# A change to a kernel

A Trainium2 kernel in Tile. Each change is traced through the code before it is run; then its result is given, and at the end why.

## The inputs

From the reference program:

~~~python
D_MODEL = 1024
BATCH = 1
SEQ = 1024
DEPTH = 1
CHUNK = 64
MIX_WIDTH = D_MODEL
ATTN_WIDTH = MIX_WIDTH // 2
LRU_WIDTH = MIX_WIDTH - ATTN_WIDTH
ATTN_HEAD_DIM = 64
ATTN_HEADS = ATTN_WIDTH // (2 * ATTN_HEAD_DIM)
LRU_BLOCKS = 8
LRU_BLOCK_DIM = LRU_WIDTH // LRU_BLOCKS
CONV_WIDTH = 4
LRU_C = 8.0
Q_BLOCK = 128
IN_COLS = 3 * ATTN_WIDTH + 2 * LRU_WIDTH
PEER_HEADS = 8
PEER_N_KEYS = 128
PEER_N_EXPERTS = PEER_N_KEYS * PEER_N_KEYS
PEER_QUERY_DIM = 256
PEER_HALF = PEER_QUERY_DIM // 2
PEER_TOPK = 16
PEER_BLOCK = 128
EPS = 1e-6
kernel_name = "hybrid_diffattn_rglru_peer"
_drawn_inputs = setup_inputs
def setup_inputs(seed: int = 0) -> dict:
    key = jax.random.key(seed)
    ks = jax.random.split(key, 24)
    f32 = jnp.float32
    L, D = DEPTH, D_MODEL
    nrm = lambda k, shape, s: jax.random.normal(k, shape, f32) * s
    a8 = jax.random.uniform(ks[14], (L, LRU_WIDTH), f32, 0.9, 0.999)
    a = a8 ** (1.0 / LRU_C)
    return {
        "x": jax.random.normal(ks[0], (BATCH, SEQ, D), f32),
        "norm1_g": 1.0 + nrm(ks[1], (L, D), 0.02),
        "w_in": nrm(ks[2], (L, D, IN_COLS), D ** -0.5),
        "lambda_q1": nrm(ks[3], (L, ATTN_HEAD_DIM), 0.1),
        "lambda_k1": nrm(ks[4], (L, ATTN_HEAD_DIM), 0.1),
        "lambda_q2": nrm(ks[5], (L, ATTN_HEAD_DIM), 0.1),
        "lambda_k2": nrm(ks[6], (L, ATTN_HEAD_DIM), 0.1),
        "subln_g": 1.0 + nrm(ks[7], (L, 2 * ATTN_HEAD_DIM), 0.02),
        "conv_w": nrm(ks[8], (L, CONV_WIDTH, LRU_WIDTH), CONV_WIDTH ** -0.5),
        "conv_b": nrm(ks[9], (L, LRU_WIDTH), 0.01),
        "w_rec_gate": nrm(ks[10], (L, LRU_BLOCKS, LRU_BLOCK_DIM, LRU_BLOCK_DIM), LRU_BLOCK_DIM ** -0.5),
        "b_rec_gate": nrm(ks[11], (L, LRU_WIDTH), 0.01),
        "w_in_gate": nrm(ks[12], (L, LRU_BLOCKS, LRU_BLOCK_DIM, LRU_BLOCK_DIM), LRU_BLOCK_DIM ** -0.5),
        "b_in_gate": nrm(ks[13], (L, LRU_WIDTH), 0.01),
        "lru_lambda": jnp.log(a) - jnp.log1p(-a),
        "w_out": nrm(ks[15], (L, MIX_WIDTH, D), MIX_WIDTH ** -0.5),
        "norm2_g": 1.0 + nrm(ks[16], (L, D), 0.02),
        "w_query": nrm(ks[17], (L, D, PEER_HEADS * PEER_QUERY_DIM), D ** -0.5),
        "sub_keys_1": nrm(ks[18], (L, PEER_N_KEYS, PEER_HALF), PEER_HALF ** -0.5),
        "sub_keys_2": nrm(ks[19], (L, PEER_N_KEYS, PEER_HALF), PEER_HALF ** -0.5),
        "expert_down": nrm(ks[20], (L, PEER_N_EXPERTS, D), D ** -0.5),
        "expert_up": nrm(ks[21], (L, PEER_N_EXPERTS, D), (PEER_HEADS * PEER_TOPK) ** -0.5),
        "norm_f_g": 1.0 + nrm(ks[22], (D,), 0.02),
    }
def setup_inputs(seed=0):
    import zlib
    import numpy as np
    out = dict(_drawn_inputs(seed))
    spreads = {}
    factors = {'lambda_q1': 4.082,
     'lambda_k1': 3.011,
     'lambda_q2': 55.874,
     'subln_g': 5.137,
     'conv_b': 2.784,
     'b_rec_gate': 64.0,
     'b_in_gate': 64.0,
     'norm2_g': 8.0,
     'norm_f_g': 7.911}
    for name, (base, spread) in spreads.items():
        noise = np.random.default_rng([zlib.crc32(name.encode()), seed]).standard_normal(out[name].shape)
        drawn = base * np.exp(spread * noise) if base else spread * noise
        out[name] = __import__('jax').numpy.asarray(drawn.astype(out[name].dtype))
    for name, factor in factors.items():
        out[name] = (out[name] * factor).astype(out[name].dtype)
    return out
~~~

## The kernel

This version passes the check below. Parts that the changes do not touch are left out, as marked.

~~~python
import math
from contextlib import ExitStack
import concourse.bass as bass
import concourse.tile as tile
from concourse import mybir
from concourse.masks import make_identity
from concourse._compat import with_exitstack
F32 = mybir.dt.float32
F32R = mybir.dt.float32r
BF = mybir.dt.bfloat16
I32 = mybir.dt.int32
U32 = mybir.dt.uint32
AF = mybir.ActivationFunctionType
ALU = mybir.AluOpType
AX = mybir.AxisListType
PSUM = bass.MemoryType.PSUM
DRAM = bass.MemoryType.DRAM
P = 128
S = 1024
D = 1024
KD = D // P
NT = S // P
HEADS = 4
CH = 64
PH = 8
NK = 128
TOPK = 16
NE = NK * NK
EPS = 1e-6
LAMBDA_INIT = 0.8 - 0.6 * math.exp(-0.0)
LRU_C = 8.0
BIG = -3.0e38
NG = 3
ND = NT - NG
TD = ND * P
SLOTS = PH * TOPK
GRP = 32
EG = 8
EQ = 4
EARLY = 4
# ... lines 41 to 50 stand in the diff
ROW_RUNS = [(0, 1), (1, 2), (2, 3), (3, 4), (4, 5), (5, 8), (8, 16)]
def bcast_rows(ap, n):
    return bass.AP(tensor=ap.tensor, offset=ap.offset, ap=[[0, P], [1, n]])
@with_exitstack
def trunk(
    ctx: ExitStack,
    tc: tile.TileContext,
    x, norm1_g, w_qk, w_v, w_lru, lam4, subln_g, conv_w, conv_b, w_ra, b_ra, w_ri, b_ri,
    lru_lam, w_out, norm2_g, w_query, keys_t, down_t, expert_down, expert_up, norm_f_g, out,
):
    nc = tc.nc
    V, A, G, T = nc.vector, nc.scalar, nc.gpsimd, nc.tensor
    const = ctx.enter_context(tc.tile_pool(name="const", bufs=1))
    dram = ctx.enter_context(tc.tile_pool(name="dram", bufs=1, space=DRAM))
    small = ctx.enter_context(tc.tile_pool(name="small", bufs=3))
    ident = const.tile([P, P], F32, name="ident")
    make_identity(nc, ident)
    ident_b = const.tile([P, P], BF, name="ident_b")
    V.tensor_copy(ident_b, ident)
    h_d = dram.tile([NT, P, D], F32, name="h_d")
    def split(src, hi, lo, eng=None):
        A.copy(hi, src)
        (eng or V).tensor_sub(lo, src, hi.bitcast(F32))
    def rstd_of(ss, n, name):
        w = list(ss.shape)
        v = small.tile(w, F32, name=f"{name}_v")
        y = small.tile(w, F32, name=f"{name}_y")
        t = small.tile(w, F32, name=f"{name}_t")
        r = small.tile(w, F32, name=f"{name}_r")
        V.tensor_scalar(v, ss, 1.0 / n, EPS, op0=ALU.mult, op1=ALU.add)
        A.activation(t, v, AF.Sqrt)
        V.reciprocal(y, t)
        V.tensor_mul(t, y, y)
        V.tensor_mul(t, t, v)
        V.tensor_scalar(t, t, -0.5, 1.5, op0=ALU.mult, op1=ALU.add)
        V.tensor_mul(r, y, t)
        return r
    def mm3(ps, wh, wl, mh, ml, first, last, pin=False):
        t = T.matmul(ps, wh, mh, start=first, stop=False)
        if pin:
            tc.keep_in_program_order(t)
        T.matmul(ps, wh, ml, start=False, stop=False)
        T.matmul(ps, wl, mh, start=False, stop=last)
    def interleave(main, other, per):
        due = 0.0
        for _ in main:
            due += per
            while due >= 1.0 - 1e-6:
                due -= 1.0
                next(other, None)
    res = ctx.enter_context(tc.tile_pool(name="res", bufs=1, side="right"))
    eids = [res.tile([P, SLOTS], I32, name=f"eid{i}") for i in range(NG)]
    gates = [res.tile([P, PH, TOPK], F32, name=f"gate{i}") for i in range(NG)]
    mix_stack = ExitStack()
    mix = mix_stack.enter_context(tc.tile_pool(name="mix", bufs=1))
    bmix = mix.tile([P, 4, S], F32, name="bmix")
    amix = {}
    sg = mix.tile([P, 1], F32, name="sg")
    nlam = mix.tile([P, 1], F32, name="nlam")
    mrow = mix.tile([1, P], BF, name="mrow")
    mcol = mix.tile([1, CH], BF, name="mcol")
    qkv_stack = ExitStack()
    qkv = qkv_stack.enter_context(tc.tile_pool(name="qkv", bufs=1))
    qT = qkv.tile([P, HEADS, S], F32, name="qT")
    kT = qkv.tile([P, HEADS, S], F32, name="kT")
    v_sb = qkv.tile([P, NT, HEADS * P], F32, name="v_sb")
    def attend(tb, at, ps_s, ps_t, ps_o):
        K = (tb + 1) * P
        qs = slice(tb * P, (tb + 1) * P)
        o_sb = at.tile([P, HEADS, P], F32, name="o_sb", bufs=1)
        ss = small.tile([P, HEADS], F32, name="ss_o")
        for hd in range(HEADS):
            es = []
            z = small.tile([P, 2], F32, name="z")
            mx = small.tile([P, 2], F32, name="mx")
            for m in range(2):
                ps = ps_s.tile([P, -(-K // 512) * 512], F32, name="ps")
                rows = slice(m * CH, (m + 1) * CH)
                for c0 in range(0, K, 512):
                    c1 = min(K, c0 + 512)
                    last = c1 == K
                    T.matmul(ps[:, c0:c1], qT[rows, hd, qs], kT[rows, hd, c0:c1],
                             start=True, stop=not last)
                    if last:
                        T.matmul(ps[:, K - CH:K], mrow, mcol, start=False, stop=True)
                V.reduce_max(out=mx[:, m:m + 1], in_=ps[:, :K], axis=AX.X)
                V.tensor_scalar(mx[:, m:m + 1], mx[:, m:m + 1], -(CH ** -0.5), None, op0=ALU.mult)
                e = at.tile([P, K], F32, name=f"e{m}", bufs=2 - m)
                A.activation(e, ps[:, :K], AF.Exp, scale=CH ** -0.5, bias=mx[:, m:m + 1],
                             accum_out=z[:, m:m + 1])
                es.append(e)
            rz = small.tile([P, 2], F32, name="rz")
            V.reciprocal(rz, z)
            rho = small.tile([P, 1], F32, name="rho")
            V.scalar_tensor_tensor(rho, z[:, 0:1], rz[:, 1:2], nlam, op0=ALU.mult, op1=ALU.mult)
            V.scalar_tensor_tensor(es[0], es[1], rho, es[0], op0=ALU.mult, op1=ALU.add)
            pT = at.tile([P, tb + 1, P], F32, name="pT")
            for k0 in range(0, tb + 1, 4):
                k1 = min(tb + 1, k0 + 4)
                pt = ps_t.tile([P, 4, P], F32, name="pt")
                for kb in range(k0, k1):
                    T.transpose(pt[:, kb - k0, :], es[0][:, kb * P:(kb + 1) * P], ident)
                A.copy(pT[:, k0:k1, :], pt[:, :k1 - k0, :])
            po = ps_o.tile([P, 512], F32, name="po")
            for kb in range(tb + 1):
                T.matmul(po[:, :P], pT[:, kb, :], v_sb[:, kb, hd * P:(hd + 1) * P],
                         start=kb == 0, stop=kb == tb)
            A.activation(o_sb[:, hd, :], po[:, :P], AF.Copy, scale=rz[:, 0:1])
            junk = at.tile([P, P], F32, name="junk_o", bufs=1)
            A.activation(junk, o_sb[:, hd, :], AF.Square, accum_out=ss[:, hd:hd + 1])
            if hd < HEADS - 1:
                yield
        r = rstd_of(ss, P, "no")
        V.tensor_tensor(o_sb, o_sb, r[:, :, None].broadcast_to([P, HEADS, P]), op=ALU.mult)
        pt = ps_t.tile([P, 4, P], F32, name="pt")
        for hd in range(HEADS):
            T.transpose(pt[:, hd, :], o_sb[:, hd, :], ident)
        amix[tb] = mix.tile([P, HEADS, P], F32, name="amix", tag="am", bufs=NT)
        A.activation(amix[tb], pt, AF.Copy, scale=sg)
        yield
    def attend_all(blocks, *pools):
        for tb in blocks:
            yield from attend(tb, *pools)
    def project_out(blocks, wo, g2b, op, ps_a, ps_t, put):
        def turn(tb, xt):
            for q in range(2):
                pt = ps_t.tile([P, 4, P], F32, name="pt")
                for j in range(4):
                    t = T.transpose(pt[:, j, :], xt[:, (4 * q + j) * P:(4 * q + j + 1) * P], ident)
                    if j == 0:
                        tc.keep_in_program_order(t)
                put(tb, q, pt)
        last = None
        for tb in blocks:
            h = op.tile([P, D], F32, name="h", bufs=1)
            xt = op.tile([P, D], F32, name="xt2", bufs=2)
            qs = slice(tb * P, (tb + 1) * P)
            nc.sync.dma_start(xt, x[qs, :])
            for c in range(2):
                sl = slice(c * 512, c * 512 + 512)
                po = ps_a.tile([P, 512], F32, name="pa")
# ... lines 192 to 196 left out
            ss = small.tile([P, 1], F32, name="ss2")
# ... lines 198 to 204 left out
            last = tb, xt
# ... lines 206 to 214 left out
    with ExitStack() as ph:
# ... lines 216 to 218 left out
        with tc.tile_pool(name="xn", bufs=2) as xn, \
                tc.tile_pool(name="ps_x", bufs=4, space=PSUM) as ps_x:
            g1b = xn.tile([P, D], F32, name="g1b", bufs=1)
            nc.scalar.dma_start(g1b, bcast_rows(norm1_g, D))
            for tb in range(NT):
# ... lines 224 to 226 left out
                ss = small.tile([P, 1], F32, name="ss1")
# ... lines 228 to 231 left out
                for q in range(2):
                    pt = ps_x.tile([P, 4, P], F32, name="pt")
                    for j in range(4):
                        T.transpose(pt[:, j, :], n[:, (4 * q + j) * P:(4 * q + j + 1) * P], ident)
                    sl = (slice(None), slice(4 * q, 4 * q + 4), slice(tb * P, (tb + 1) * P))
# ... lines 237 to 251 left out
        ps_m = ph.enter_context(tc.tile_pool(name="ps_m", bufs=3, space=PSUM))
        def project(wk, w_ap, evac):
            ps = [ps_m.tile([P, 512], F32, name="pp") for _ in range(2)]
            for kh in range(2):
                raw = wk.tile([P, 4, P], F32, name="wraw")
                nc.sync.dma_start(raw, w_ap[:, 4 * kh:4 * kh + 4, :])
                wh = wk.tile([P, 4, P], F32R, name="wh")
                wl = wk.tile([P, 4, P], F32R, name="wl")
                split(raw, wh, wl)
                for half in range(2):
                    sl = slice(half * 512, half * 512 + 512)
                    for k in range(4):
                        mm3(ps[half], wh[:, k, :], wl[:, k, :], nH[:, 4 * kh + k, sl],
                            nL[:, 4 * kh + k, sl], kh == 0 and k == 0, kh == 1 and k == 3)
            for half in range(2):
                evac(slice(half * 512, half * 512 + 512), ps[half])
        wk = ph.enter_context(tc.tile_pool(name="wkl", bufs=3))
        lr = ph.enter_context(tc.tile_pool(name="lr", bufs=1))
        ps_g = ph.enter_context(tc.tile_pool(name="ps_g", bufs=1, space=PSUM))
# ... lines 271 to 290 left out
        A.activation(u, u, AF.Exp, scale=-1.0)
        V.tensor_scalar(acc, u, 2.0, None, op0=ALU.add)
# ... lines 293 to 301 left out
        V.scalar_tensor_tensor(sp, acc, 2.0, sp, op0=ALU.mult, op1=ALU.add)
        for i, f in enumerate((LRU_C, -LRU_C, -2.0 * LRU_C)):
            V.tensor_scalar(spn[:, i, :], sp, f, None, op0=ALU.mult)
        def lru(cts):
            for ct in cts:
                xr = lr.tile([P, 4 + S], F32, name="xr")
                V.memset(xr[:, 0:4], 0.0)
                project(wk, w_lru[ct], lambda sl, ps: A.copy(xr[:, 4 + sl.start:4 + sl.stop], ps))
                yield
                gg = lr.tile([P, S], F32, name="gg")
                project(wk, w_lru[4 + ct],
                        lambda sl, ps: A.activation(gg[:, sl], ps, AF.Gelu_apprx_tanh))
                halves = []
                for c0, pool, tag in ((0, lr, None), (512, mix, "am")):
                    def half(name):
                        if tag:
                            return pool.tile([P, 512], F32, name=name + "h", tag=tag, bufs=NT)
                        return pool.tile([P, 512], F32, name=name)
                    y = lr.tile([P, 512], F32, name="y", bufs=2)
                    A.activation(y, xr[:, 1 + c0:513 + c0], AF.Identity, scale=cw[:, ct, 0:1],
                                 bias=cb[:, ct:ct + 1])
                    for t in range(1, 4):
                        V.scalar_tensor_tensor(y, xr[:, 1 + t + c0:513 + t + c0],
                                               cw[:, ct, t:t + 1], y, op0=ALU.mult, op1=ALU.add)
                    halves.append((c0, y, half("r"), half("ig"), half("a"), half("e2")))
                for c0, y, r, ig, a, e2 in halves:
                    for dst, w, b in ((r, wra, bra), (ig, wri, bri)):
                        ps = ps_g.tile([P, 512], F32, name="pg")
                        T.matmul(ps, w[:, ct, :], y, start=True, stop=True)
                        A.activation(dst, ps, AF.Sigmoid, bias=b[:, ct:ct + 1])
                for c0, y, r, ig, a, e2 in halves:
                    A.activation(a, r, AF.Exp, scale=spn[:, 1, ct:ct + 1])
                    A.activation(e2, r, AF.Exp, scale=spn[:, 2, ct:ct + 1])
                    A.activation(r, r, AF.Tanh, scale=spn[:, 0, ct:ct + 1])
                    V.scalar_tensor_tensor(e2, e2, 1.0, r, op0=ALU.add, op1=ALU.mult)
                    V.tensor_scalar(e2, e2, 1e-12, None, op0=ALU.max)
                before = 0.0
                for c0, y, r, ig, a, e2 in halves:
                    A.activation(e2, e2, AF.Sqrt)
                    V.tensor_mul(ig, ig, y)
                    V.tensor_mul(ig, ig, e2)
                    V.tensor_tensor_scan(y, a, ig, before, op0=ALU.mult, op1=ALU.add)
# ... lines 344 to 352 stand in the diff
            vT = lr.tile([P, S], F32, name="gg")
            project(wk, w_v[hd], lambda sl, ps: A.copy(vT[:, sl], ps))
            for t0 in range(0, NT, 4):
                pt = ps_m.tile([P, 4, P], F32, name="pp")
# ... lines 357 to 367 stand in the diff
        kt = qp.tile([P, 2, NK], F32, name="kt", bufs=1)
        nc.scalar.dma_start(kt, keys_t.rearrange("s d k -> d s k"))
        for ct in range(2 * PH):
            ps = [ps_m.tile([P, 512], F32, name="pa") for _ in cuts]
            for kh in range(2):
                raw = qp.tile([P, 4, P], F32, name="wraw")
                nc.sync.dma_start(raw, w_query[ct, :, 4 * kh:4 * kh + 4, :])
                wh = qp.tile([P, 4, P], F32R, name="wh")
                wl = qp.tile([P, 4, P], F32R, name="wl")
                split(raw, wh, wl)
                for p, (c0, c1) in zip(ps, cuts):
                    for k in range(4):
                        kk = 4 * kh + k
                        mm3(p[:, :c1 - c0], wh[:, k, :], wl[:, k, :], xH[:, kk, c0:c1],
                            xL[:, kk, c0:c1], kk == 0, kk == KD - 1)
            qt = qp.tile([P, n], F32, name="qt")
            for p, (c0, c1) in zip(ps, cuts):
                A.copy(qt[:, c0:c1], p[:, :c1 - c0])
            s = qp.tile([P, nb, NK], F32, name="s")
            for t0 in range(0, nb, 4):
                t1 = min(nb, t0 + 4)
                pss = ps_s.tile([P, 4, NK], F32, name="pa")
                for t in range(t0, t1):
                    T.matmul(pss[:, t - t0, :], qt[:, t * P:(t + 1) * P], kt[:, ct % 2, :],
                             start=True, stop=True)
                A.copy(s[:, t0:t1, :], pss[:, :t1 - t0, :])
            for t in range(nb):
                largest16(v12[:, t, ct, :], i12[:, t, ct, :], s[:, t, :])
            yield
# ... lines 397 to 402 left out
    th_i = const.tile([P, TOPK, TOPK], BF, name="th_i")
    th_n = const.tile([P, TOPK, TOPK], BF, name="th_n")
    th_j = const.tile([P, TOPK, TOPK], BF, name="th_j")
    for m in range(TOPK):
        V.memset(th_i[:, m, :], float(ROW_S[m]))
        V.memset(th_n[:, m, :], float(ROW_N[m - 1] if m else 0))
        V.memset(th_j[:, m, :], float(m))
    def over_heads(t):
        return t[:, None, :, :].broadcast_to([P, PH, TOPK, TOPK])
# ... lines 412 to 416 left out
    def top_k(v12, i12, tk, k1, k2, gate):
        v1, v2 = v12[:, 0::2, :], v12[:, 1::2, :]
        cand = tk.tile([P, PH, NCAND], F32, name="cand")
        for r0, r1 in ROW_RUNS:
# ... lines 421 to 423 left out
            V.tensor_tensor(o, v1[:, :, r0:r1, None].broadcast_to([P, PH, w, n]),
                            v2[:, :, None, 0:n].broadcast_to([P, PH, w, n]), op=ALU.add)
        sc16 = tk.tile([P, PH, TOPK], F32, name="sc16")
        pos = tk.tile([P, PH, TOPK], U32, name="pos")
        for hh in range(PH):
            largest16(sc16[:, hh, :], pos[:, hh, :], cand[:, hh, :])
        ex = tk.tile([P, PH, TOPK], F32, name="ex")
        z = small.tile([P, PH], F32, name="zk")
        V.tensor_tensor(ex, sc16, sc16[:, :, 0:1].broadcast_to([P, PH, TOPK]), op=ALU.subtract)
        A.activation(ex, ex, AF.Exp)
        V.tensor_reduce(out=z, in_=ex, axis=AX.X, op=ALU.add)
# ... lines 435 to 446 stand in the diff
        def passed(t, th):
# ... lines 448 to 455 stand in the diff
        V.tensor_tensor(wt, ge, over_heads(th_n), op=ALU.mult)
        tree_sum(jb, wt)
        V.tensor_sub(jb, pb, jb)
        passed(jb, th_j)
        key_at(k2, 1)
    def final_norm(acc, tmp, tb):
        ss = small.tile([P, 1], F32, name="ss3")
        A.activation(tmp, acc, AF.Square, accum_out=ss)
        r = rstd_of(ss, D, "n3")
        V.scalar_tensor_tensor(tmp, acc, r, gfb, op0=ALU.mult, op1=ALU.mult)
        nc.sync.dma_start(out[tb * P:(tb + 1) * P, :], tmp)
    x2_d = dram.tile([NG, P, D], F32, name="x2_d")
    head_stack = ExitStack()
    v12_stack = ExitStack()
    vp = v12_stack.enter_context(tc.tile_pool(name="v12_g", bufs=1, side="right"))
    v12 = vp.tile([P, NG, 2 * PH, TOPK], F32, name="v12")
    i12 = vp.tile([P, NG, 2 * PH, TOPK], U32, name="i12")
    wo_pool = head_stack.enter_context(tc.tile_pool(name="wo", bufs=1))
    wo, g2b = load_out(wo_pool)
    at = head_stack.enter_context(tc.tile_pool(name="at_d", bufs=2))
    ps_s = head_stack.enter_context(tc.tile_pool(name="ps_sd", bufs=2, space=PSUM))
    ps_t = head_stack.enter_context(tc.tile_pool(name="ps_td", bufs=1, space=PSUM))
# ... lines 478 to 483 stand in the diff
        def put(tb, q, pt):
            sl = (slice(None), slice(4 * q, 4 * q + 4), slice(tb * P, (tb + 1) * P))
            split(pt, xH[sl], xL[sl])
        with tc.tile_pool(name="op_g", bufs=1) as op:
            interleave(project_out(range(NG), wo, g2b, op, ps_a, ps_t, put), rest,
                       A_OUT / (NG + 1))
        with tc.tile_pool(name="qp_g", bufs=3, side="right") as qp:
            interleave(query(xH, xL, NG, v12, i12, qp, ps_a, ps_a), rest, A_QRY / (2 * PH))
    with tc.tile_pool(name="tk_g", bufs=1, side="right") as tk:
        for tb in range(NG):
            k1 = tk.tile([P, PH, TOPK], BF, name="k1")
            k2 = tk.tile([P, PH, TOPK], BF, name="k2")
            top_k(v12[:, tb], i12[:, tb], tk, k1, k2, gates[tb])
            V.scalar_tensor_tensor(eids[tb], k1.rearrange("p h r -> p (h r)"), float(NK),
                                   k2.rearrange("p h r -> p (h r)"), op0=ALU.mult, op1=ALU.add)
    v12_stack.close()
    gx = ctx.enter_context(tc.tile_pool(name="gx", bufs=1, side="right"))
    rows = ctx.enter_context(tc.tile_pool(name="rows", bufs=5, side="right"))
    def gathered():
        def gather(table, tb, s):
            r = rows.tile([P, D], F32, name="row")
            nc.gpsimd.indirect_dma_start(
                out=r, out_offset=None, in_=table,
                in_offset=bass.IndirectOffsetOnAxis(ap=eids[tb][:, s:s + 1], axis=0))
            return r
        for tb in range(NG):
# ... lines 510 to 516 left out
            def down(g):
                for s in range(g * GRP, (g + 1) * GRP):
                    r = gather(expert_down, tb, s)
                    tc.keep_in_program_order(V.scalar_tensor_tensor(
                        r, r, 1.0, x2, op0=ALU.mult, op1=ALU.mult, accum_out=act[:, s:s + 1]))
                    yield
                sl = slice(g * GRP, (g + 1) * GRP)
                A.activation(w[:, sl], act[:, sl], AF.Gelu_apprx_tanh)
                V.tensor_mul(w[:, sl], w[:, sl], gate[:, sl])
            def up(g):
                for s in range(g * GRP, (g + 1) * GRP):
                    r = gather(expert_up, tb, s)
                    tc.keep_in_program_order(V.scalar_tensor_tensor(
                        acc, r, w[:, s:s + 1], acc, op0=ALU.mult, op1=ALU.add))
# ... lines 531 to 538 left out
    steps = gathered()
    due = [0.0]
    def gather_steps(n):
        due[0] += n
        while due[0] >= 1.0 - 1e-6:
            due[0] -= 1.0
            next(steps, None)
    with tc.tile_pool(name="x2T", bufs=1, side="right") as x2T_pool:
        x2T = x2T_pool.tile([P, KD, TD], F32, name="x2T")
# ... lines 548 to 554 stand in the diff
                    next(rest, None)
                gather_steps(G_OUT / (ND + 1))
        head_stack.close()
        qkv_stack.close()
        mix_stack.close()
        xd = ctx.enter_context(tc.tile_pool(name="xd", bufs=1))
        xH = xd.tile([P, KD, TD], F32R, name="xdH")
        xL = xd.tile([P, KD, TD], F32R, name="xdL")
        for k in range(KD):
            split(x2T[:, k, :], xH[:, k, :], xL[:, k, :])
    gf_pool = ctx.enter_context(tc.tile_pool(name="gf", bufs=1, side="right"))
    gfb = gf_pool.tile([P, D], F32, name="gfb")
    nc.scalar.dma_start(gfb, bcast_rows(norm_f_g, D))
    HT = TD // 2
    act_d = {}
    gw_d = dram.tile([TD // TG, P, NK, TG], F32, name="gw_d")
    def down_all(e, dp, ga, ps_d, pin=False):
        pd = [ps_d.tile([P, 512], F32, name="pd") for _ in range(2)]
        for kh in range(2):
            raw = dp.tile([P, 4, P], F32, name="draw", bufs=3)
            nc.sync.dma_start(raw, down_t[e, :, 4 * kh:4 * kh + 4, :])
            wh = dp.tile([P, 4, P], F32R, name="dh")
            wl = dp.tile([P, 4, P], F32R, name="dl")
            split(raw, wh, wl)
            for c in range(2):
                sl = slice(c * HT, (c + 1) * HT)
                for k in range(4):
                    mm3(pd[c][:, :HT], wh[:, k, :], wl[:, k, :], xH[:, 4 * kh + k, sl],
                        xL[:, 4 * kh + k, sl], kh == 0 and k == 0, kh == 1 and k == 3,
                        pin and kh == 0 and c == 0 and k == 0)
        for c in range(2):
            A.activation(ga[:, c * HT:(c + 1) * HT], pd[c][:, :HT], AF.Gelu_apprx_tanh)
    early = [e for g in range(NK // EG) for e in range(g * EG, g * EG + EARLY)]
    with ExitStack() as ph:
        dp = ph.enter_context(tc.tile_pool(name="dp0", bufs=2))
        ps_d = ph.enter_context(tc.tile_pool(name="ps_d0", bufs=3, space=PSUM))
        todo = iter(early)
        left = [0.0]
        def early_downs(n):
            left[0] += n
            while left[0] >= 1.0 - 1e-6:
                left[0] -= 1.0
                e = next(todo, None)
                if e is None:
                    return
                ga = dp.tile([P, TD], F32, name="ga0", bufs=3)
                down_all(e, dp, ga, ps_d, pin=True)
                act_d[e] = dram.tile([P, TD], F32, name=f"act{e}")
                nc.scalar.dma_start(act_d[e], ga)
        vp = v12_stack.enter_context(tc.tile_pool(name="v12_d", bufs=1, side="right"))
        v12 = vp.tile([P, ND, 2 * PH, TOPK], F32, name="v12")
        i12 = vp.tile([P, ND, 2 * PH, TOPK], U32, name="i12")
# ... lines 607 to 625 stand in the diff
                gate = gate.rearrange("p h r -> p (h r)")
                for i in range(2, 5):
# ... lines 628 to 639 stand in the diff
        ps_g = ph.enter_context(tc.tile_pool(name="ps_g0", bufs=3, space=PSUM))
        key_f = oh.tile([P, P], F32, name="key_f", bufs=1)
        G.iota(key_f, pattern=[[1, P]], base=0, channel_multiplier=0,
# ... lines 643 to 678 stand in the diff
    for b in range(ND):
        nc.scalar.dma_start(acc[b], h_d[NG + b])
    with ExitStack() as ph:
        dp = ph.enter_context(tc.tile_pool(name="dp1", bufs=2))
        wp = ph.enter_context(tc.tile_pool(name="wp", bufs=EG + 1))
        gp = ph.enter_context(tc.tile_pool(name="gp", bufs=2))
        ps_d = ph.enter_context(tc.tile_pool(name="ps_d1", bufs=3, space=PSUM))
        ps_u = ph.enter_context(tc.tile_pool(name="ps_u", bufs=5, space=PSUM))
        gws = {}
        ws = {}
        def weigh(e):
            if e % EQ == 0:
                gws[e // EQ] = gw = gp.tile([P, TD // TG, EQ * TG], F32, name="gw")
                nc.sync.dma_start(gw, gw_d[:, :, e:e + EQ, :].rearrange("a p e t -> p a (e t)"))
            gw = gws[e // EQ]
            ga = dp.tile([P, TD], F32, name="ga")
# ... lines 695 to 698 left out
            j = e % EQ
            gv = ga.rearrange("p (a t) -> p a t", t=TG)
            V.tensor_tensor(gv, gv, gw[:, :, j * TG:(j + 1) * TG], op=ALU.mult)
            wh = wp.tile([P, TD], F32R, name="w_h")
            wl = wp.tile([P, TD], F32R, name="w_l")
            split(ga, wh, wl)
            ws[e] = (wh, wl)
        for e in range(EG):
# ... lines 707 to 715 stand in the diff
                    nc.sync.dma_start(raw, expert_up[e * P:(e + 1) * P, sl])
                    uh = dp.tile([P, 512], F32R, name="uh")
                    ul = dp.tile([P, 512], F32R, name="ul")
                    split(raw, uh, ul)
# ... lines 720 to 730 stand in the diff
        o = rows.tile([P, D], F32, name="row")
        final_norm(acc[b], o, NG + b)
def kernel(**inputs):
    import numpy as _np
    import concourse.bacc as _bacc
    import concourse.tile as _tile
    from concourse import mybir as _mybir
    from concourse.bass_utils import run_bass_kernel_spmd as _run
# ... lines 739 to 741 left out
    def cols(v):
        return v.reshape(-1, P).T
    w_in = a["w_in"][0]
    host = {
        "x": a["x"][0],
        "norm1_g": a["norm1_g"][0],
        "w_qk": tiles(w_in[:, 0:1024], P),
# ... lines 749 to 751 left out
        "subln_g": a["subln_g"].T,
# ... lines 753 to 762 left out
        "keys_t": _np.stack([a["sub_keys_1"][0].T, a["sub_keys_2"][0].T]),
        "down_t": a["expert_down"][0].reshape(NK, P, KD, P).transpose(0, 3, 2, 1),
# ... lines 765 to 770 left out
    for name, v in host.items():
        v = _np.ascontiguousarray(v)
        arrays[f"in_{name}"] = v
        args.append(nc.dram_tensor(f"in_{name}", v.shape, _mybir.dt.from_np(v.dtype),
                                   kind="ExternalInput").ap())
    args.append(nc.dram_tensor("out_0", (S, D), _mybir.dt.float32, kind="ExternalOutput").ap())
# ... lines 777 to 780 left out
~~~

## The check

Each version is built for the chip and then run in the instruction-level simulator with its race detector on. The run must end, and the outputs must be finite and agree with the reference within bounds. A version can fail by a data race, a semaphore race, a deadlock, NaN or inf, wrong values, a read of memory that it has not written, or a refusal by the build. The simulator fills memory that was never written with NaN and refuses most reads of bytes that still belong to an earlier tile. Tile gives a tile its slot at its first write; tiles of one tag take their slots in the order in which the code first writes them, while other ready work may be reordered; a deadlock over slots is found when the kernel is built.

## Change 1, to the kernel above

~~~diff
--- before.py
+++ after.py
@@ -41,10 +41,11 @@
 TG = 32
 ACT_PARTS = 1
 TB = 16
-A_OUT, A_QRY = 2, 14
+A_ATT, A_OUT, A_QRY = 6, 3, 11
 G_OUT, G_QRY, G_TOPK, G_OH = 40, 60, 0, 140
 G_UP = 2 * NG * SLOTS - (G_OUT + G_QRY + G_TOPK + G_OH)
-E_QRY, E_TOPK, E_OH = 4, 20, 34
+E_QRY, E_TOPK, E_OH = 8, 20, 30
+LAST = 12
 ROW_N = [TOPK // (i + 1) for i in range(TOPK)]
 ROW_S = [sum(ROW_N[:i]) for i in range(TOPK)]
 NCAND = sum(ROW_N)
@@ -344,9 +345,9 @@
                     before = y[:, 511:512]
                     V.tensor_mul(bmix[:, ct, c0:c0 + 512], y, gg[:, c0:c0 + 512])
                 yield
-        for _ in lru((0, 1)):
-            pass
         for hd in range(HEADS):
+            for _ in lru((hd,)):
+                pass
             project(wk, w_qk[4 + hd], lambda sl, ps: A.copy(kT[:, hd, sl], ps))
             project(wk, w_qk[hd], lambda sl, ps: A.copy(qT[:, hd, sl], ps))
         for hd in range(HEADS):
@@ -357,11 +358,6 @@
                 for t in range(4):
                     T.transpose(pt[:, t, :], vT[:, (t0 + t) * P:(t0 + t + 1) * P], ident)
                 A.copy(v_sb[:, t0:t0 + 4, hd * P:(hd + 1) * P], pt)
-        at = ph.enter_context(tc.tile_pool(name="at_g", bufs=2))
-        ps_s = ph.enter_context(tc.tile_pool(name="ps_sg", bufs=2, space=PSUM))
-        ps_t = ph.enter_context(tc.tile_pool(name="ps_tg", bufs=1, space=PSUM))
-        ps_o = ph.enter_context(tc.tile_pool(name="ps_og", bufs=1, space=PSUM))
-        interleave(lru((2, 3)), attend_all(range(NG), at, ps_s, ps_t, ps_o), HEADS * NG / 4)
     def query(xH, xL, nb, v12, i12, qp, ps_m, ps_s):
         n = nb * P
         cuts = [(0, n)] if n <= 512 else [(0, n // 2), (n // 2, n)]
@@ -435,12 +431,12 @@
         V.reciprocal(z, z)
         V.tensor_tensor(gate, ex, z[:, :, None].broadcast_to([P, PH, TOPK]), op=ALU.mult)
         ib = tk.tile([P, 2 * PH, TOPK], BF, name="ib")
-        V.tensor_copy(ib, i12)
+        A.copy(ib, i12)
         db = tk.tile([P, 2 * PH, TOPK], BF, name="db")
         V.tensor_copy(db[:, :, 0:1], ib[:, :, 0:1])
         V.tensor_sub(db[:, :, 1:16], ib[:, :, 1:16], ib[:, :, 0:15])
         pb = tk.tile([P, PH, TOPK], BF, name="pb")
-        V.tensor_copy(pb, pos)
+        A.copy(pb, pos)
         ge = tk.tile([P, PH, TOPK, TOPK], BF, name="ge")
         wt = tk.tile([P, PH, TOPK, TOPK], BF, name="wt")
         jb = tk.tile([P, PH, TOPK], BF, name="jb")
@@ -448,8 +444,9 @@
             V.tensor_tensor(ge, t[:, :, None, :].broadcast_to([P, PH, TOPK, TOPK]), over_heads(th),
                             op=ALU.is_ge)
         def key_at(dst, half):
-            V.tensor_tensor(wt, ge, db[:, half::2, :, None].broadcast_to([P, PH, TOPK, TOPK]),
-                            op=ALU.mult)
+            dx = tk.tile([P, PH, TOPK, TOPK], BF, name="dx")
+            A.copy(dx, db[:, half::2, :, None].broadcast_to([P, PH, TOPK, TOPK]))
+            V.tensor_tensor(wt, ge, dx, op=ALU.mult)
             tree_sum(dst, wt)
         passed(pb, th_i)
         key_at(k1, 0)
@@ -478,6 +475,7 @@
     ps_o = head_stack.enter_context(tc.tile_pool(name="ps_od", bufs=1, space=PSUM))
     ps_a = head_stack.enter_context(tc.tile_pool(name="ps_a", bufs=2, space=PSUM))
     rest = attend_all(range(NG, NT), at, ps_s, ps_t, ps_o)
+    interleave(attend_all(range(NG), at, ps_s, ps_t, ps_o), rest, A_ATT / (HEADS * NG))
     with tc.tile_pool(name="xg", bufs=1, side="right") as xg:
         xH = xg.tile([P, KD, NG * P], F32R, name="xgH")
         xL = xg.tile([P, KD, NG * P], F32R, name="xgL")
@@ -548,7 +546,7 @@
         def put(tb, q, pt):
             A.copy(x2T[:, 4 * q:4 * q + 4, (tb - NG) * P:(tb - NG + 1) * P], pt)
         with tc.tile_pool(name="op_d", bufs=1) as op:
-            n_rest = HEADS * ND - A_OUT - A_QRY
+            n_rest = HEADS * ND - A_ATT - A_OUT - A_QRY
             ready = n_rest // HEADS
             for _ in project_out(range(NG, NT), wo, g2b, op, ps_a, ps_t, put):
                 for _ in range(-(-n_rest // (ND - ready))):
@@ -607,19 +605,25 @@
         with tc.tile_pool(name="qp_d", bufs=3) as qp, \
                 tc.tile_pool(name="ps_q", bufs=3, space=PSUM) as ps_m, \
                 tc.tile_pool(name="ps_qs", bufs=2, space=PSUM) as ps_s:
-            for n, _ in enumerate(query(xH, xL, ND, v12, i12, qp, ps_m, ps_s)):
+            for _ in query(xH, xL, ND, v12, i12, qp, ps_m, ps_s):
                 gather_steps(G_QRY / (2 * PH))
-                if n >= 2 * PH - E_QRY:
-                    early_downs(1)
+                early_downs(E_QRY / (2 * PH))
         sl_pool = ph.enter_context(tc.tile_pool(name="sl", bufs=1))
         slot_t = [sl_pool.tile([P, 5, P], BF, name=f"slot_t{b}") for b in range(ND)]
         slot_a = [sl_pool.tile([P, ACT_PARTS, P], F32, name=f"slot_a{b}") for b in range(ND)]
         with ExitStack() as p2:
             tk = p2.enter_context(tc.tile_pool(name="tk_d", bufs=1, side="right"))
             ps_t = p2.enter_context(tc.tile_pool(name="ps_k", bufs=2, space=PSUM))
+            def turn(b, five):
+                pt = ps_t.tile([P, 5, P], BF, name="ptk")
+                for i in range(5):
+                    T.transpose(pt[:, i, :], five[:, i, :], ident_b)
+                A.copy(slot_t[b], pt)
+                A.copy(slot_a[b], pt[:, 5 - ACT_PARTS:5, :])
+            last = None
             for b in range(ND):
                 early_downs(E_TOPK / ND)
-                five = tk.tile([P, 5, P], BF, name="five")
+                five = tk.tile([P, 5, P], BF, name="five", bufs=2)
                 gate = tk.tile([P, PH, TOPK], F32, name="gate_d")
                 top_k(v12[:, b], i12[:, b], tk, five[:, 1, :].rearrange("p (h r) -> p h r", h=PH),
                       five[:, 0, :].rearrange("p (h r) -> p h r", h=PH), gate)
@@ -628,12 +632,11 @@
                     V.tensor_copy(five[:, i, :], gate)
                     if i < 4:
                         V.tensor_sub(gate, gate, five[:, i, :])
-                pt = ps_t.tile([P, 5, P], BF, name="ptk")
-                for i in range(5):
-                    T.transpose(pt[:, i, :], five[:, i, :], ident_b)
-                A.copy(slot_t[b], pt)
-                A.copy(slot_a[b], pt[:, 5 - ACT_PARTS:5, :])
+                if last:
+                    turn(*last)
+                last = b, five
                 gather_steps(G_TOPK / ND)
+            turn(*last)
         v12_stack.close()
         oh = ph.enter_context(tc.tile_pool(name="oh", bufs=2))
         st_pool = ph.enter_context(tc.tile_pool(name="stage", bufs=2))
@@ -643,36 +646,49 @@
                allow_small_or_imprecise_dtypes=True)
         key_t = oh.tile([P, P, TB], BF, name="key_t", bufs=1)
         V.tensor_copy(key_t, key_f[:, :, None].broadcast_to([P, P, TB]))
-        for tg in range(TD // TG):
-            st = st_pool.tile([P, NK, TG], F32, name="st")
-            for t0 in range(0, TG, TB):
-                b, tt = divmod(tg * TG + t0, P)
-                def per_slot(i):
-                    return slot_t[b][:, i, None, tt:tt + TB].broadcast_to([P, P, TB])
-                o2 = oh.tile([P, P, TB], BF, name="o2")
-                o1 = oh.tile([P, P, TB], BF, name="o1", bufs=1)
-                V.tensor_tensor(o2, key_t, per_slot(0), op=ALU.is_equal)
-                V.tensor_tensor(o1, key_t, per_slot(1), op=ALU.is_equal)
-                parts = []
-                for i in range(2, 5):
-                    op = oh.tile([P, P, TB], BF, name=f"o1_{i}")
-                    if i < 5 - ACT_PARTS:
-                        V.tensor_tensor(op, o1, per_slot(i), op=ALU.mult)
-                    else:
-                        for t in range(TB):
-                            A.activation(op[:, :, t], o1[:, :, t], AF.Copy,
-                                         scale=slot_a[b][:, i - 5 + ACT_PARTS, tt + t:tt + t + 1])
-                    parts.append(op)
-                for t4 in range(0, TB, 4):
-                    ps = ps_g.tile([P, 4, P], F32, name="pg")
-                    for t in range(t4, t4 + 4):
-                        for i, op in enumerate(parts):
-                            T.matmul(ps[:, t - t4, :], o2[:, :, t], op[:, :, t],
-                                     start=i == 0, stop=i == 2)
-                    A.copy(st[:, :, t0 + t4:t0 + t4 + 4], ps.rearrange("p t i -> p i t"))
-                early_downs(E_OH * TB / TD)
-                gather_steps(G_OH * TB / TD)
-            nc.scalar.dma_start(gw_d[tg], st)
+        def one_hots(t0):
+            b, tt = divmod(t0, P)
+            def per_slot(i):
+                return slot_t[b][:, i, None, tt:tt + TB].broadcast_to([P, P, TB])
+            o2 = oh.tile([P, P, TB], BF, name="o2")
+            o1 = oh.tile([P, P, TB], BF, name="o1", bufs=1)
+            V.tensor_tensor(o2, key_t, per_slot(0), op=ALU.is_equal)
+            V.tensor_tensor(o1, key_t, per_slot(1), op=ALU.is_equal)
+            parts = []
+            for i in range(2, 5):
+                op = oh.tile([P, P, TB], BF, name=f"o1_{i}")
+                if i < 5 - ACT_PARTS:
+                    V.tensor_tensor(op, o1, per_slot(i), op=ALU.mult)
+                else:
+                    for t in range(TB):
+                        A.activation(op[:, :, t], o1[:, :, t], AF.Copy,
+                                     scale=slot_a[b][:, i - 5 + ACT_PARTS, tt + t:tt + t + 1])
+                parts.append(op)
+            return o2, parts
+        def weights(t0, o2, parts):
+            if t0 % TG == 0:
+                sts[t0 // TG] = st_pool.tile([P, NK, TG], F32, name="st")
+            st = sts[t0 // TG]
+            for t4 in range(0, TB, 4):
+                ps = ps_g.tile([P, 4, P], F32, name="pg")
+                for t in range(t4, t4 + 4):
+                    for i, op in enumerate(parts):
+                        T.matmul(ps[:, t - t4, :], o2[:, :, t], op[:, :, t],
+                                 start=i == 0, stop=i == 2)
+                c = t0 % TG + t4
+                A.copy(st[:, :, c:c + 4], ps.rearrange("p t i -> p i t"))
+            if (t0 + TB) % TG == 0:
+                nc.scalar.dma_start(gw_d[t0 // TG], st)
+        sts = {}
+        last = None
+        for t0 in range(0, TD, TB):
+            now = one_hots(t0)
+            early_downs(E_OH * TB / TD)
+            if last:
+                weights(*last)
+            last = t0, *now
+            gather_steps(G_OH * TB / TD)
+        weights(*last)
         early_downs(len(early))
     acc_pool = ctx.enter_context(tc.tile_pool(name="acc", bufs=1))
     acc = [acc_pool.tile([P, D], F32, name=f"acc{b}") for b in range(ND)]
@@ -707,9 +723,12 @@
             weigh(e)
         n_steps = 2 * NK
         for g in range(NK // EG):
-            for half in range(2):
+            for second in range(2):
+                half = (g + second) % 2
                 sl = slice(half * 512, half * 512 + 512)
-                pu = [ps_u.tile([P, 512], F32, name="pu") for _ in range(ND)]
+                begin, end = second or g == 0, not second or g + 1 == NK // EG
+                if begin:
+                    pu = [ps_u.tile([P, 512], F32, name="pu") for _ in range(ND)]
                 for j in range(EG):
                     e = g * EG + j
                     raw = dp.tile([P, 512], F32, name="uraw", bufs=3)
@@ -720,11 +739,12 @@
                     wh, wl = ws[e]
                     for b in range(ND):
                         bs = slice(b * P, (b + 1) * P)
-                        mm3(pu[b], wh[:, bs], wl[:, bs], uh, ul, j == 0, j == EG - 1)
-                    if half == 1 and g + 1 < NK // EG:
+                        mm3(pu[b], wh[:, bs], wl[:, bs], uh, ul, begin and j == 0,
+                            end and j == EG - 1)
+                    if second and g + 1 < NK // EG:
                         weigh(e + EG)
-                    gather_steps(G_UP / n_steps)
-                for b in range(ND):
+                    gather_steps(G_UP / (n_steps - LAST))
+                for b in range(ND if end else 0):
                     V.tensor_add(acc[b][:, sl], acc[b][:, sl], pu[b])
         gather_steps(2 * NG * SLOTS + 1)
     for b in range(ND):
~~~

### Trace

1. The diff, hunk by hunk.
   - Constants: `A_ATT = 6`, `A_OUT = 3`, `A_QRY = 11`, `E_QRY = 8`, `E_OH = 30`, `LAST = 12`.
   - LRU: `lru((hd,))` now runs inside the q/k loop; tags `am`, `gg`, `y`, `pp`.
   - The pools `at_g`, `ps_sg`, `ps_tg`, `ps_og` and their `interleave` go.
   - `top_k`: two casts and one broadcast copy move to `A`; new tag `dx`.
   - Head: a new `interleave(attend_all(range(NG)...), rest, ...)` on `at`, `ps_s`, `ps_t`, `ps_o`.
   - `n_rest` subtracts `A_ATT`.
   - Query of the dense part: `early_downs` is spread evenly.
   - Slot transposes move to `turn`, one block late; `five` gets `bufs=2`.
   - One-hots: split into `one_hots` and `weights`, one step late; tags `o2`, `o1_i`, `st`, `pg`.
   - Up projection: halves alternate and `pu` is carried over a group boundary.

2. Counts. `rest` covers blocks 3 to 7, with 3 yields at heads 0 to 2 plus a last one, so 4 per block and 20 in all. 6 + 3 + 11 = 20, so `n_rest = 20 - 20 = 0` and `ready = 0`; `-(-0 // 5)` is 0 and no division by zero arises. `project_out` is paced with `NG + 1 = 4` steps of 0.75, which gives 3, and the query has 16 steps of 11/16, which gives 11. These agree.

3. LRU order. `lru((hd,))` is drained for ct 0 to 3. Per ct, four `am` tiles (`r`, `ig`, `a`, `e2` of the upper half) use `bufs=NT` = 8 slots. All are read by the end of that ct. Later eight `amix` tiles take the tag in order, so no `amix` stands before a needed LRU tile. `bmix[:, ct, :]` is written for all four ct before the head. `gg` has one slot, shared with `vT`, which is written after the last LRU use. This closes.

4. The head interleave. Two `attend` generators now share one set of pools. Question: do two blocks in flight fit the slots? The pools are `at` with `bufs=2`, `ps_sd` 2, `ps_td` 1, `ps_od` 1. Inside `attend`: `o_sb = at.tile([P, HEADS, P], F32, name="o_sb", bufs=1)`, and `po = ps_o.tile([P, 512], F32, name="po")` in the single-slot pool.
   First trips by hand, with `per = 6 / 12 = 0.5`:
   - main, tb 0, head 0: `A.activation(o_sb[:, hd, :], po[:, :P], ...)` first-writes o_sb(0), which takes the one slot. `due` = 0.5.
   - main, tb 0, head 1: writes o_sb(0)[:, 1]. `due` = 1.0, so `next(rest, None)` runs.
   - rest, tb 3, head 0: a fresh `o_sb(3)` of the same tag, and a `po` for tb 3. The matmuls write that `po`; the same activation then first-writes o_sb(3).
   - main, tb 0, head 2: needs its own `po`, then writes o_sb(0)[:, 2].

5. Can o_sb(3) get the slot at that point? The slot frees only when every access to o_sb(0) is done. These include heads 2 and 3, the `V.tensor_tensor(o_sb, o_sb, r...)` after the fourth head, and the four transposes into `pt`. All of these come from later resumptions of main. With one slot, o_sb(3) must wait.

6. Could the scheduler get round it by running main's heads 2 and 3 first, since other ready work may be reordered? Scores, exponentials and `pT` of tb 0 head 2 could perhaps advance: `ps`, `e0`, `e1`, `pT` of tb 3 head 0 are freed by its transposes and matmuls, which need no `o_sb`. But main's head 2 must first-write its `po` after the `po` of tb 3 head 0, by tag order. That earlier `po` is released only by its reader, the activation that writes o_sb(3). So:
   - `po` for (0, head 2) waits for the release of `po` for (3, head 0);
   - that release waits for the activation into o_sb(3);
   - that activation waits for the one `o_sb` slot;
   - the slot waits for o_sb(0)'s last accessors, among them the activation of head 2 that reads `po` for (0, head 2).

   The ring is closed. Should `po` for (3, head 0) be held back instead, tag order still puts it before (0, head 2), so no order breaks the ring. The former code never had two `attend` bodies open: `interleave(lru((2, 3)), attend_all(...))` paired attention with LRU, and `rest` ran beside projection and query, which do not write `o_sb` or `po`.

7. `top_k`. `A.copy(ib, i12)` reads uint32 in SBUF and writes bf16; indices are below 128 and exact. `dx` is `[P, 8, 16, 16]` bf16, 4096 bytes per partition, single slot, written whole before `wt` reads it, twice per call. `db` is written by `V` before `key_at`. No fault here.

8. `turn` in the slot phase. `five` for block b is written, then the older `five` is transposed; two are live and `bufs=2`. Block b + 2 first-writes after `turn(b)` is traced. `turn(*last)` handles block 4, before `v12_stack.close()` and before `slot_t` is read. This closes.

9. One-hots. At t0 = 16, `one_hots(16)` takes the second slots of `o2` and `o1_i`, then `weights(0)` reads the first. At t0 = 32, the needed slots were freed by `weights(0)`. `o1` with one slot is consumed inside `one_hots`. `st` is allocated at t0 % 32 = 0, filled by two calls at c = 0..12 and 16..28, stored at (t0 + 16) % 32 = 0. The last is t0 = 624, group 19, stored by the final `weights`. Complete.

10. Up projection. g = 0: half 0 begins and ends; half 1 begins only. g = 1 starts at half 1, `begin` false, accumulates on the same `pu`, ends; then half 0 begins. g = 15 starts with half 1, matching g = 14's second; its second, half 0, begins and ends. Five `pu` tiles in five slots; the next five wait for the `tensor_add` reads traced before. `start` is given once per tile in its own bank, so no other group's written-bits are cleared. Correct.

11. `early_downs`: 8 + 20 + 30 = 58 of 64, and the closing `early_downs(len(early))` takes the rest. Fine.

12. Weighing. Every place but the head interleave closes. There, two blocks of `attend` share `o_sb` with one slot and `po` with one slot, and the wait ring of step 6 holds on every schedule that keeps tag order. It is met when the build allocates slots, before anything runs. The forecast is a deadlock found by the build.

Verdict before the run: it deadlocks (chance of passing: 4 in 100).

### Result

The version deadlocked.

~~~text
DeadlockException: Deadlock detected!
Tile xt2_2911 (needed by I-2912, InstDMACopy from kernel.py::189) is waiting for a slot of tag 'xt2' (without tag= or offset=, a tile's tag is its name) of pool 'op_g' (bufs=2); all of that tag's slots are held by xt2_2777, xt2_2816.
Tile o_sb_2132 (needed by I-2167, InstActivation from kernel.py::159) is waiting for a slot of tag 'o_sb' (without tag= or offset=, a tile's tag is its name) of pool 'at_d' (bufs=1); all of that tag's slots are held by o_sb_2070.
Tile po_2195 (needed by I-2196, InstMatmult from kernel.py::157) is waiting for a slot of tag 'po' (without tag= or offset=, a tile's tag is its name) of pool 'ps_od' (bufs=1); all of that tag's slots are held by po_2162.
Tile rz_2265 (needed by I-2266, InstReciprocal from kernel.py::144) is waiting for a slot of tag 'rz' (without tag= or offset=, a tile's tag is its name) of pool 'small' (bufs=3); all of that tag's slots are held by rz_2150, rz_2186, rz_2216.
Tile e1_2301 (needed by I-2302, InstActivation from kernel.py::140) is waiting for a slot of tag 'e1' (without tag= or offset=, a tile's tag is its name) of pool 'at_d' (bufs=1); all of that tag's slots are held by e1_2263.
Tile ps_2328 (needed by I-2329, InstMatmult from kernel.py::133) is waiting for a slot of tag 'ps' (without tag= or offset=, a tile's tag is its name) of pool 'ps_sd' (bufs=2); all of that tag's slots are held by ps_2296, ps_2321.
Tile e0_2326 (needed by I-2327, InstActivation from kernel.py::140) is waiting for a slot of tag 'e0' (without tag= or offset=, a tile's tag is its name) of pool 'at_d' (bufs=2); all of that tag's slots are held by e0_2256, e0_2294.
If the tiles on a line above must be live at the same time, raise bufs= for their tag or give some of them another tag.
  line 797, in kernel: with _tile.TileContext(nc, schedule_with_timeline_sim=True) as tc:
~~~

## Trying a fix

Steps 4 to 6 found the ring: o_sb_2132, needed by I-2167, waits for o_sb_2070, and po_2195 waits for po_2162. A repair needs a second o_sb place; a short-lived pool adds nothing to later space peaks, unlike bufs=2 in at_d.

~~~diff
--- before.py
+++ after.py
@@ -116,8 +116,8 @@
     kT = qkv.tile([P, HEADS, S], F32, name="kT")
     v_sb = qkv.tile([P, NT, HEADS * P], F32, name="v_sb")
-    def attend(tb, at, ps_s, ps_t, ps_o):
+    def attend(tb, at, ps_s, ps_t, ps_o, o_pool):
         K = (tb + 1) * P
         qs = slice(tb * P, (tb + 1) * P)
-        o_sb = at.tile([P, HEADS, P], F32, name="o_sb", bufs=1)
+        o_sb = o_pool.tile([P, HEADS, P], F32, name="o_sb", bufs=1)
         ss = small.tile([P, HEADS], F32, name="ss_o")
         for hd in range(HEADS):
@@ -475,6 +475,8 @@
     ps_o = head_stack.enter_context(tc.tile_pool(name="ps_od", bufs=1, space=PSUM))
     ps_a = head_stack.enter_context(tc.tile_pool(name="ps_a", bufs=2, space=PSUM))
-    rest = attend_all(range(NG, NT), at, ps_s, ps_t, ps_o)
-    interleave(attend_all(range(NG), at, ps_s, ps_t, ps_o), rest, A_ATT / (HEADS * NG))
+    rest = attend_all(range(NG, NT), at, ps_s, ps_t, ps_o, at)
+    with tc.tile_pool(name="os_g", bufs=1, side="right") as os_g:
+        interleave(attend_all(range(NG), at, ps_s, ps_t, ps_o, os_g), rest,
+                   A_ATT / (HEADS * NG))
     with tc.tile_pool(name="xg", bufs=1, side="right") as xg:
         xH = xg.tile([P, KD, NG * P], F32R, name="xgH")
~~~

Each generator has one open block and now its own o_sb slot, so the activation that frees po never waits for an o_sb slot that the other generator holds. All other single-slot tags are used up within one step, and two open blocks fit the three ss_o slots. The new pool takes 2048 bytes per partition and closes before xg opens. The remaining risk is space or order in the later reworked phases, partly behind left-out lines; passing is likely. Chance of passing: 86 in 100.

The patched version passed the check.

The run confirms that a second `o_sb` place in `os_g` lets slot allocation finish, and that the later reworked phases pass with it; it does not test `bufs=2` in `at_d` for space, and the patched version was not run on a chip. The patch cures the fault for the check. It keeps the interleave and every pacing count, and costs 2048 bytes per partition while `os_g` is open. The printed code shows no further place to mend.

## Why change 1 failed

The rule that decides is the one on slots: a tile takes its slot at its first write, tiles of one tag are first written in code order, and a slot returns only after the last access. Before the change these lines were protected because attention for blocks 0 to 2 ran beside `lru((2, 3))`, and `rest` ran beside projection and query. None of these three writes a tile of tag `o_sb` or `po`; the variable `po` in `project_out` names a tile of tag `pa` in `ps_a`.

On a chip. The build stops while the instructions are being ordered, so no program exists and nothing reaches a chip.

The trace in hindsight. The forecast of a deadlock was right, and for the right cause; steps 4 to 6 decided it.

Step 6 is false in a side remark: "`ps`, `e0`, `e1`, `pT` of tb 3 head 0 are freed by its transposes and matmuls". `ps` is freed by `V.reduce_max` and the `Exp` activation, and `e1` by `V.scalar_tensor_tensor`. The ring does not depend on it.

Step 2's pacing of `project_out` as "`NG + 1 = 4` steps" rests on left-out lines. The other counts recompute: 20 steps of `rest`, 64 early blocks, 4096 bytes for `dx`, group 19 last. The first result settles the doubt in step 6 about reordering. That build stopped before the later places could run; the patched version ran them and passed.

To carry over. When a change interleaves two generators that share tile pools, take each tag whose slots, one or more, can all be held across a `yield`. Check whether the other generator must first-write that tag before the first resumes, and whether the instruction that is then blocked also keeps a slot that the first needs.
